# A change to a kernel

A Trainium2 kernel in Tile for eight cores. Each change is traced through the code before it is run; then its result is given, and at the end why.

## The inputs

From the reference program:

~~~python
D_MODEL = 1024
BATCH = 1
SEQ = 1024
DEPTH = 1
CHUNK = 64
Q_BLOCK = 2 * CHUNK
D_MIX = D_MODEL
ATTN_HEADS = 8
HEAD_DIM = 64
D_ATTN = ATTN_HEADS * HEAD_DIM
D_CONV = D_MIX - D_ATTN
CONV_WIDTH = 3
N_EXPERTS = 32
TOP_K = 4
D_EXPERT = D_MODEL
SWIGLU_LIMIT = 7.0
SWIGLU_ALPHA = 1.702
MOE_BLOCK = 128
N_MOD = 6
EPS = 1e-6
SPLITS = (D_ATTN, 2 * D_ATTN, 3 * D_ATTN, 3 * D_ATTN + ATTN_HEADS,
          3 * D_ATTN + ATTN_HEADS + D_CONV, 3 * D_ATTN + ATTN_HEADS + 2 * D_CONV)
D_IN_PROJ = 3 * D_ATTN + ATTN_HEADS + 3 * D_CONV
kernel_name = "hybrid_fox_shortconv_moe_adaln"
_drawn_inputs = setup_float32
def setup_float32(seed: int = 0) -> dict:
    key = jax.random.key(0)
    ks = jax.random.split(key, 20)
    L, D = DEPTH, D_MODEL
    nrm = jax.random.normal
    return {
        "x": nrm(ks[0], (BATCH, SEQ, D), jnp.float32),
        "c": nrm(ks[1], (BATCH, D), jnp.float32),
        "w_ada": nrm(ks[2], (L, D, N_MOD * D), jnp.float32) * (0.5 * D ** -0.5),
        "b_ada": nrm(ks[3], (L, N_MOD * D), jnp.float32) * 0.01,
        "norm1_w": 1.0 + 0.1 * nrm(ks[4], (L, D), jnp.float32),
        "w_in": nrm(ks[5], (L, D, D_IN_PROJ), jnp.float32) * D ** -0.5,
        "b_forget": 3.0 + 0.5 * nrm(ks[6], (L, ATTN_HEADS), jnp.float32),
        "q_norm_w": 1.0 + 0.1 * nrm(ks[7], (L, HEAD_DIM), jnp.float32),
        "k_norm_w": 1.0 + 0.1 * nrm(ks[8], (L, HEAD_DIM), jnp.float32),
        "conv_w": nrm(ks[9], (L, CONV_WIDTH, D_CONV), jnp.float32) * CONV_WIDTH ** -0.5,
        "attn_out_norm_w": 1.0 + 0.1 * nrm(ks[10], (L, D_ATTN), jnp.float32),
        "conv_out_norm_w": 1.0 + 0.1 * nrm(ks[11], (L, D_CONV), jnp.float32),
        "w_out": nrm(ks[12], (L, D_MIX, D), jnp.float32) * D_MIX ** -0.5,
        "norm2_w": 1.0 + 0.1 * nrm(ks[13], (L, D), jnp.float32),
        "w_router": nrm(ks[14], (L, D, N_EXPERTS), jnp.float32) * D ** -0.5,
        "b_router": nrm(ks[15], (L, N_EXPERTS), jnp.float32) * 0.01,
        "w_gate_up": nrm(ks[16], (L, N_EXPERTS, D, 2 * D_EXPERT), jnp.float32) * D ** -0.5,
        "b_gate_up": nrm(ks[17], (L, N_EXPERTS, 2 * D_EXPERT), jnp.float32) * 0.01,
        "w_down": nrm(ks[18], (L, N_EXPERTS, D_EXPERT, D), jnp.float32) * D_EXPERT ** -0.5,
        "b_down": nrm(ks[19], (L, N_EXPERTS, D), jnp.float32) * 0.01,
    }
def setup_float32(seed=0):
    import zlib
    import numpy as np
    out = dict(_drawn_inputs(seed))
    spreads = {}
    factors = {'b_ada': 3.027,
     'q_norm_w': 3.563,
     'k_norm_w': 3.945,
     'b_router': 6.101,
     'b_gate_up': 29.273,
     'b_down': 35.677}
    for name, (base, spread) in spreads.items():
        noise = np.random.default_rng([zlib.crc32(name.encode()), seed]).standard_normal(out[name].shape)
        drawn = base * np.exp(spread * noise) if base else spread * noise
        out[name] = __import__('jax').numpy.asarray(drawn.astype(out[name].dtype))
    for name, factor in factors.items():
        out[name] = (out[name] * factor).astype(out[name].dtype)
    return out
def setup_inputs():
    return {k: jnp.asarray(v).astype(jnp.bfloat16) for k, v in setup_float32(0).items()}
~~~

## The kernel

This version passes the check below. Parts that the changes do not touch are left out, as marked.

~~~python
from contextlib import ExitStack
import concourse.bass as bass
from concourse import dve_ops, mybir
from concourse.kernels.custom_comms.mesh import (
    tile_mesh_allgather_device,
    tile_mesh_alltoall_device,
)
BF = mybir.dt.bfloat16
F32 = mybir.dt.float32
I32 = mybir.dt.int32
ACTF = mybir.ActivationFunctionType
OP = mybir.AluOpType
AX = mybir.AxisListType
# ... lines 14 to 17 left out
NBK = 3
CH = 128 * NBK
NJ = 3
# ... lines 21 to 32 left out
def kernel(tc, ins, outs):
    nc = tc.nc
    V, S, G, T = nc.vector, nc.scalar, nc.gpsimd, nc.tensor
# ... lines 36 to 38 left out
    def dep(a, b):
        tc.add_manual_dep(
            a.ins, b.ins.name,
            mybir.DependencyInfo(mybir.DependencyClass.Sync, mybir.DependencyReason.DATA),
            reason="throttle",
        )
    with es:
        es.enter_context(tc.manual_schedule())
        cp = es.enter_context(tc.sbuf_pool(name="const", bufs=1))
        wp = es.enter_context(tc.sbuf_pool(name="wts", bufs=1))
        pp = es.enter_context(tc.psum_pool(name="ps", bufs=1))
        dp = es.enter_context(tc.tile_pool(name="dr", bufs=1, space=bass.MemoryType.DRAM))
        def ps(name, shape=(128, 512), dt=F32, bufs=8):
            return pp.tile(list(shape), dt, name=name, tag="ps", bufs=bufs)
# ... lines 53 to 55 left out
        pw = pW.__enter__()
        wout = pw.tile([128, 8, 1024], BF, name="wout")
        pO = tc.sbuf_pool(name="pO", bufs=1)
        po_ = pO.__enter__()
        xT = po_.tile([128, 8, 1024], BF, name="xT")
        wpj = po_.tile([128, 8, 392], BF, name="wpj")
        wps = po_.tile([128, 8, 392], BF, name="wps")
# ... lines 63 to 66 left out
        def xload(t):
            xt.append(pa.tile([128, 1024], BF, name=f"x{t}", tag="xt", bufs=5))
            nc.sync.dma_start(out=xt[t][:], in_=x[0, t * 128:(t + 1) * 128, :])
        c8 = cp.tile([8, 128], BF, name="c8")
        vA = cp.tile([14, 128], BF, name="vA")
        vB = cp.tile([16, 128], BF, name="vB")
        vC = cp.tile([96, 128], BF, name="vC")
        vD = cp.tile([2, 64], BF, name="vD")
        def rows(dst, src, eng=nc.scalar):
            return eng.dma_start(out=dst, in_=src.rearrange("o (k p) -> (o k) p", p=128))
# ... lines 77 to 82 stand in the diff
        for t in range(5):
            xload(t)
        ident = cp.tile([128, 128], BF, name="ident")
        G.memset(ident[:], 1.0)
        G.affine_select(out=ident[:], in_=ident[:], pattern=[[-1, 128]], compare_op=OP.is_equal, fill=0.0, base=0, channel_multiplier=1)
        ones = cp.tile([128, 128], BF, name="ones")
        V.memset(ones[:], 1.0)
# ... lines 90 to 92 left out
        G.memset(u_inc[:], 1.0)
        G.affine_select(out=u_inc[:], in_=u_inc[:], pattern=[[1, 128]], compare_op=OP.is_ge, fill=0.0, base=0, channel_multiplier=-1)
        mask_qk = cp.tile([128, 128], BF, name="mask_qk")
        G.memset(mask_qk[:], 0.0)
        G.affine_select(out=mask_qk[:], in_=mask_qk[:], pattern=[[-1, 128]], compare_op=OP.is_ge, fill=-30000.0, base=0, channel_multiplier=1)
        mask_kq = cp.tile([128, 128], BF, name="mask_kq")
        G.memset(mask_kq[:], 0.0)
        G.affine_select(out=mask_kq[:], in_=mask_kq[:], pattern=[[1, 128]], compare_op=OP.is_ge, fill=-30000.0, base=0, channel_multiplier=-1)
# ... lines 101 to 113 left out
        iota_q = cp.tile([128, 128], BF, name="iota_q")
# ... lines 115 to 131 left out
        def rsqrt(dst, src, n, scale):
            nt_n[0] += 1
            i = nt_n[0]
            v = cp.tile([128, n], F32, name=f"nv_{i}")
            a = cp.tile([128, n], F32, name=f"na_{i}")
            V.tensor_scalar(v[:], src, 0.5 * scale, 0.5 * EPS, OP.mult, OP.add)
            V.tensor_scalar(dst.bitcast(I32), v[:].bitcast(I32), -0.5, float(0x5F3759DF - 0x400000), OP.mult, OP.add)
            for _ in range(2):
                if n == 1:
                    V.scalar_tensor_tensor(a[:], dst, v[:], dst, OP.mult, OP.mult)
                else:
                    V.tensor_tensor(a[:], dst, dst, OP.mult)
                    V.tensor_tensor(a[:], a[:], v[:], OP.mult)
                V.scalar_tensor_tensor(dst, a[:], 1.5, dst, OP.subtract, OP.mult)
        def cols(src, n, m, name):
            p = ps("pvec", (128, 128), BF)
            T.transpose(p[0:m, 0:n], src, ident[0:n, 0:n])
            d = cp.tile([m, n], F32, name=name)
            V.tensor_copy(out=d[:], in_=p[0:m, 0:n])
            return d
        cpz = ps("pc", (128, 8), BF)
        T.transpose(cpz[:], c8[:], ident[0:8, 0:8])
        sil = cp.tile([128, 8], BF, name="sil")
        ce = cp.tile([128, 8], F32, name="ce")
        S.activation(ce[:], cpz[:], ACTF.Exp, scale=-1.0)
        V.tensor_scalar(ce[:], ce[:], 1.0, None, OP.add)
# ... lines 158 to 163 stand in the diff
                T.matmul(mps[:, j:j + 1], lhsT=wada[:, k, j * 128:(j + 1) * 128], rhs=sil[:, k:k + 1], start=(k == 0), stop=(k == 7), skip_group_check=True)
        modsh = cp.tile([128, 6], F32, name="modsh")
        V.tensor_tensor(modsh[:], mps[:], vtA[:, 8:14], OP.add)
        moda = cp.tile([128, 8, 6], F32, name="moda")
# ... lines 168 to 173 stand in the diff
            junk = pa.tile([128, 1024], BF, name="junk", tag=f"junk{t in (2, 4, 6)}", bufs=1)
            p = ps("pxt", (128, 8, 128), BF)
            for k in range(8):
                T.transpose(p[:, k, :], xt[t][:, k * 128:(k + 1) * 128], ident[:])
            if t in (2, 4, 6):
                V.scalar_tensor_tensor(junk[:], xt[t][:], 1.0, xt[t][:], OP.mult, OP.mult, accum_out=ss[:, t:t + 1])
            else:
                S.activation(junk[:], xt[t][:], ACTF.Square, accum_out=ss[:, t:t + 1])
# ... lines 182 to 193 stand in the diff
        nc.sync.dma_start(out=vD[1:2, :], in_=ins["k_norm_w"][:, :])
# ... lines 195 to 203 stand in the diff
        rows(vC[64:96, :], ins["b_down"][0], nc.sync)
        brow = cp.tile([1, 32], BF, name="brow")
        nc.sync.dma_start(out=brow[:], in_=ins["b_router"][:, :])
        wr = cp.tile([128, 8, 32], BF, name="wr")
        nc.sync.dma_start(out=wr[:], in_=ins["w_router"][0].rearrange("(k p) n -> p k n", p=128))
# ... lines 209 to 228 stand in the diff
                    hs = slice(h * 1024, (h + 1) * 1024)
                    pf(wgu[e][k][:, hs], gsrc(e, k)[:, hs])
            for k in dk:
                pf(wdn[e][k][:, :], dsrc(e, k))
        wosrc = ins["w_out"][0].rearrange("(k p) n -> p k n", p=128)
        for k in range(8):
            pf(wout[:, k, :], wosrc[:, k, :])
        load_expert(0)
        zt = pw.tile([128, 1024], BF, name="zt")
        G.memset(zt[:], 0.0)
# ... lines 239 to 271 stand in the diff
            S.activation(sq[:, 2 * hh:2 * hh + 2, :], qkv[:, 2 * hh:2 * hh + 2, 0:128], ACTF.Square)
            if hh:
                hp = slice(2 * hh - 2, 2 * hh)
# ... lines 275 to 287 stand in the diff
        rsqrt(rq[:].rearrange("p a b -> p (a b)"), ssq[:].rearrange("p a b -> p (a b)"), 16, 1.0 / 64)
        qtok = pb.tile([128, 8, 66], BF, name="qtok")
        ktok = pb.tile([128, 8, 66], BF, name="ktok")
        vaug = pb.tile([128, 8, 65], BF, name="vaug")
        G.memset(qtok[:, :, 64:66], 1.0)
        G.memset(vaug[:, :, 64:65], 1.0)
        G.tensor_copy(out=vaug[:, :, 0:64], in_=qkv[:, :, 128:192])
# ... lines 295 to 307 stand in the diff
        def conv_proj(hh):
            pv = ps("pc2", (128, 2, 256))
            for t in range(2):
                tt = 2 * hh + t
                for k in range(8):
                    T.matmul(pv[:, t, 0:192], lhsT=xT[:, k, tt * 128:(tt + 1) * 128], rhs=wps[:, k, 193:385], start=(k == 0), stop=(k == 7), skip_group_check=True)
            for t in range(2):
                tt = 2 * hh + t
                S.activation(cv[:, tt, :], pv[:, t, 0:192], ACTF.Copy, scale=rs[:, tt:tt + 1])
# ... lines 317 to 330 stand in the diff
        V.tensor_scalar(qaug[:, 0:512], pqf[:, 0:512], qkw[:], None, OP.mult)
        S.activation(qaug[:, 512:1024], pqf[:, 512:1024], ACTF.Copy, scale=qkw[:])
        pk = ps("pk", (128, 8, 128), BF)
        pkf = pk[0:66].rearrange("p a b -> p (a b)")
        for t in range(8):
            T.transpose(pk[0:66, t, :], ktok[:, t, :], ident[:])
        S.copy(kaug[:, 512:1024], pkf[:, 512:1024])
        V.tensor_copy(out=kaug[:, 0:512], in_=pkf[:, 0:512])
        zc = pb.tile([128, 8, 64], BF, name="zc")
        zw = [pb.tile([128, 8, 64], BF, name=f"zw{j}") for j in range(3)]
        def conv_elem():
            G.tensor_tensor(cv[:, :, 64:192], cv[:, :, 64:192], bias[:, 257:385].unsqueeze(1).broadcast_to([128, 8, 128]), OP.add)
            G.tensor_tensor(zc[:], cv[:, :, 64:128], cv[:, :, 128:192], OP.mult)
# ... lines 344 to 379 stand in the diff
        def warm(n):
            pw_ = ps("pwarm")
            for _ in range(n):
                T.matmul(pw_[:], lhsT=ones[:], rhs=g1b[:, 0:512], start=True, stop=True)
        m2 = cp.tile([128, 4, 2], F32, name="m2")
        mx = cp.tile([128, 8], F32, name="mx")
        dgm = pb.tile([128, 8, 128], BF, name="dgm", tag="sq")
        dgmf = dgm[:].rearrange("p a b -> p (a b)")
        ptA = pb.tile([128, 2688], BF, name="ptA", tag="at")
        pt = [ptA[:, 0:1024], ptA[:, 1024:1920], ptA[:, 1920:2688]] + [pb.tile([128, 1024 - 128 * j], BF, name=f"pt{j}")[:] for j in range(3, 8)]
        send = pb.tile([128, 8, 64], BF, name="send")
# ... lines 391 to 402 left out
        def mkdiag(c):
            hs = slice(4 * c, 4 * c + 4)
# ... lines 405 to 408 left out
        def pass2(c):
            for j in range(8):
                q0 = max(j * 128, c * 512)
                q1 = (c + 1) * 512
                if q0 >= q1:
                    continue
                w = q1 - q0
                p = ps("ps2")
                diag = q0 == j * 128
                T.matmul(p[:, 0:w], lhsT=kaug[0:64, j * 128:(j + 1) * 128], rhs=qaug[0:64, q0:q1], start=True, stop=False, skip_group_check=True)
                T.matmul(p[:, 0:w], lhsT=ones[:], rhs=dgmf[:, q0:q1], start=False, stop=not diag, skip_group_check=True)
                if diag:
                    T.matmul(p[:, 0:128], lhsT=ident[:], rhs=mask_kq[:], start=False, stop=True, skip_group_check=True)
                S.activation(pt[j][:, q0 - 128 * j:q1 - 128 * j], p[:, 0:w], ACTF.Exp, bias=ncum[:, j:j + 1])
        def pvmm(c):
            po = ps("po", (128, 4, 128))
            for t in range(4):
                i = 4 * c + t
                for j in range(i + 1):
                    T.matmul(po[:, t, 0:65], lhsT=pt[j][:, (i - j) * 128:(i - j + 1) * 128], rhs=vaug[:, j, :], start=(j == 0), stop=(j == i), skip_group_check=True)
            rl = cp.tile([128, 4], F32, name="rl", tag="rl", bufs=2)
            V.reciprocal(rl[:], po[:, :, 64])
            V.tensor_tensor(send[:, 4 * c:4 * c + 4, :], po[:, :, 0:64], rl[:].unsqueeze(2).broadcast_to([128, 4, 64]), OP.mult)
        for i in range(4):
# ... lines 433 to 448 stand in the diff
        T.matmul(py[:, 1:8, :], lhsT=xs1m[:], rhs=zw[1][:, 0:7, :], start=False, stop=False, skip_group_check=True)
        T.matmul(py[:, 1:8, :], lhsT=xs2m[:], rhs=zw[0][:, 0:7, :], start=False, stop=True, skip_group_check=True)
        V.tensor_tensor(sendc[:], py[:], cv[:, :, 0:64], OP.mult)
        tile_mesh_alltoall_device(tc, recc[:], sendc[:], replica_groups=RG)
# ... lines 453 to 459 stand in the diff
        pL3 = es.enter_context(tc.sbuf_pool(name="pL3", bufs=1, reuse_waits="tile"))
        wgu[2] = [pL3.tile([128, 2048], BF, name=f"wgu2_{k}")[:] for k in range(8)]
        load_slabs(2, range(8), ())
        pP = tc.sbuf_pool(name="post", bufs=1)
        pp_ = pP.__enter__()
        ss2 = cp.tile([128, 2], F32, name="ss2")
        r2 = cp.tile([128, 2], F32, name="r2")
        j2 = pp_.tile([128, 8, 64], BF, name="j2")
        mxT = pp_.tile([128, 8, 128], BF, name="mxT")
        for a, src in ((1, recc), (0, rec)):
            pmx = ps("pmx", (128, 4, 128), BF)
            for b in range(4):
                T.transpose(pmx[:, b, :], src[:].rearrange("p a b -> p (a b)")[:, 128 * b:128 * b + 128], ident[:])
            if a == 0:
                S.activation(j2[:], src[:], ACTF.Square, accum_out=ss2[:, 0:1])
            for b in range(4):
                i = 4 * a + b
                V.tensor_scalar(mxT[:, i, :], pmx[:, b, :], vtB[:, 8 + i:9 + i], None, OP.mult)
# ... lines 478 to 486 stand in the diff
        for a, dst in ((1, pwc), (0, pwa)):
            for h in range(2):
                hs = slice(h * 512, (h + 1) * 512)
                dst[h] = ps(f"pw{a}{h}")
                for k in range(4):
                    T.matmul(dst[h][:], lhsT=mxT[:, 4 * a + k, :], rhs=wout[:, 4 * a + k, hs], start=(k == 0), stop=(k == 3))
        for h in range(2):
            hs = slice(h * 512, (h + 1) * 512)
            V.scalar_tensor_tensor(x1[:, hs], pwc[h][:], r2[:, 1:2], xown[:, hs], OP.mult, OP.add)
        for h in range(2):
            hs = slice(h * 512, (h + 1) * 512)
# ... lines 498 to 517 left out
        V.tensor_copy(out=v4[:, 0:4], in_=v8[:, 0:4])
# ... lines 519 to 522 left out
        wsend = cp.tile([128, 8, 16], F32, name="wsend")
        msk = cp.tile([128, 32], BF, name="msk")
        h2 = pp_.tile([128, 1024], BF, name="h2")
        h2f = [pp_.tile([128, 512], F32, name=f"h2f{h}") for h in range(2)]
        V.tensor_scalar(msk[:], lgr[:], 1e38, None, OP.is_ge)
        ex = cp.tile([128, 32], F32, name="ex")
        S.activation(ex[:], lg[:], ACTF.Exp, bias=nv1[:])
        S.activation(dmy[:], ex[:, 0:1], ACTF.Silu)
        ppl = ps("ppl", (128, 2, 32))
# ... lines 532 to 543 stand in the diff
            hs = slice(h * 512, (h + 1) * 512)
# ... lines 545 to 553 stand in the diff
        mp = es.enter_context(tc.sbuf_pool(name="moe", bufs=1, reuse_waits="tile"))
        wdn[2] = [pL.tile([128, 1024], BF, name=f"wdn2_{k}")[:] for k in range(8)]
        load_slabs(2, (), range(8))
        tot = cp.tile([128, 4, 8], F32, name="tot")
# ... lines 558 to 591 stand in the diff
            V.tensor_scalar(vals[:, :, 0, :], asel, iota_p[:], None, OP.mult)
            for v, srcv in ((1, iota_r[:]), (2, whi[:, e, :]), (3, wlo[:, e, :])):
                V.tensor_tensor(vals[:, :, v, :], asel, srcv.unsqueeze(2).broadcast_to([128, 8, NB9]), OP.mult)
            pidx = ps("pidx", (128, 5, NB9))
            for r in range(8):
                T.matmul(pidx[:].rearrange("p a b -> p (a b)"), lhsT=oh[:, r, :], rhs=vals[:, r, :, :].rearrange("p a b -> p (a b)"), start=(r == 0), stop=(r == 7))
            tb = cp.tile([128, 5, NB9], F32, name=f"tb{e}")
            V.tensor_copy(out=tb[:], in_=pidx[:])
            tok = cp.tile([128, NB9], F32, name=f"tok{e}")
            V.tensor_tensor(tok[:], tb[:, 0, :], tb[:, 1, :], OP.add)
            gi = cp.tile([128, NB9], I32, name=f"gidx{e}")
            V.tensor_copy(out=gi[:], in_=tok[:])
            rw = cp.tile([128, NB9], F32, name=f"roww{e}")
            V.tensor_tensor(rw[:], tb[:, 2, :], tb[:, 3, :], OP.add)
            sf = cp.tile([128, NB9], F32, name=f"sf{e}")
            V.tensor_scalar(sf[:], tb[:, 4, :], -1.0, 1.0, OP.mult, OP.add)
            si = cp.tile([128, NB9], I32, name=f"sidx{e}")
            V.scalar_tensor_tensor(si[:], sf[:], dump[:], tok[:], OP.mult, OP.add)
# ... lines 610 to 616 stand in the diff
        ub = [mp.tile([128, CH], BF, name=f"ub{i}") for i in range(2)]
        G.memset(yT[:], 0.0)
        bc1024 = nc.gpsimd.to_reg(1023)
        bc1152 = nc.gpsimd.to_reg(1151)
        def gather(e, j):
            xgs = []
            for b in range(NBK):
                i = NBK * j + b
                xg = mp.tile([128, 1024], BF, name="xg", tag="xg", bufs=3)
                G.indirect_dma_start(out=xg[:], out_offset=None, in_=hg[:], in_offset=bass.IndirectOffsetOnAxis(ap=gidx[e][:, i:i + 1], axis=0), bounds_check=bc1024, oob_is_err=False)
                xgs.append(xg)
            return xgs
        def spread(e, xgs, br):
            XT = XTb[e % 2]
            for b in br:
                p = ps("pxg", (128, 8, 128), BF)
                for k in range(8):
                    T.transpose(p[:, k, :], xgs[b][:, k * 128:(k + 1) * 128], ident[:])
                if b == 1:
                    V.tensor_copy(out=XT[:, :, b * 128:(b + 1) * 128], in_=p[:])
                else:
                    S.copy(XT[:, :, b * 128:(b + 1) * 128], p[:])
        def regs(e, j):
            shp = []
            for eng, E in ((T, ET.PE), (S, ET.Activation), (V, ET.DVE)):
                ci = 4 + 4 * j + e
                v = nc.values_load(cnti[0:1, ci:ci + 1], engines=[E], min_val=1, max_val=CH, skip_runtime_bounds_check_because="the counts are clamped to 1..CH before they are stored")
                r = eng.shape_register(4 * j + e)
                eng.move_shape([r], [[(1, v)]])
                shp.append(r)
            return shp
        def gateup(e, shp, hr):
            rp, ra, rv = shp
            XT = XTb[e % 2]
            for h in hr:
                pg_ = ps("pgate")
                pu_ = ps("pup")
                for k in range(8):
                    T.matmul(pg_[:, 0:CH].shape_from_register(rp), lhsT=wgu[e][k][:, h * 128:(h + 1) * 128], rhs=XT[:, k, :].shape_from_register(rp), start=(k == 0), stop=(k == 7))
                for k in range(8):
                    T.matmul(pu_[:, 0:CH].shape_from_register(rp), lhsT=wgu[e][k][:, 1024 + h * 128:1024 + (h + 1) * 128], rhs=XT[:, k, :].shape_from_register(rp), start=(k == 0), stop=(k == 7))
                s_ = sb[h % 2]
                u_ = ub[h % 2]
                gc = 16 * e + h
                V.tensor_scalar(s_[:].shape_from_register(rv), pg_[:, 0:CH].shape_from_register(rv), vtC[:, gc:gc + 1], 7.0, OP.add, OP.min)
                S.activation(s_[:].shape_from_register(ra), s_[:].shape_from_register(ra), ACTF.Silu, scale=1.702)
                V.tensor_scalar(u_[:].shape_from_register(rv), pu_[:, 0:CH].shape_from_register(rv), bu1[:, gc + 8:gc + 9], -6.0, OP.add, OP.max)
                V.tensor_scalar(u_[:].shape_from_register(rv), u_[:].shape_from_register(rv), 8.0, None, OP.min)
                V.custom_op(dve_ops.TENSOR_MUL_SAT, out=act[:, h, :].shape_from_register(rv), in0=u_[:].shape_from_register(rv), in1=s_[:].shape_from_register(rv), s0=3e38, s1=-3e38)
        def down(e, shp):
            rp, ra, rv = shp
            for d in range(8):
                p = ps("pdn")
                for h in range(8):
                    T.matmul(p[:, 0:CH].shape_from_register(rp), lhsT=wdn[e][h][:, d * 128:(d + 1) * 128], rhs=act[:, h, :].shape_from_register(rp), start=(h == 0), stop=(h == 7))
                bd = 64 + 8 * e + d
                S.activation(yT[:, d, :].shape_from_register(ra), p[:, 0:CH].shape_from_register(ra), ACTF.Identity, bias=vtC[:, bd:bd + 1], scale=1.0 / 1.702)
        def scatter(e, j):
            for b in range(NBK):
                i = NBK * j + b
                p = ps("pyt", (128, 8, 128), BF)
                for d in range(8):
                    T.transpose(p[:, d, :], yT[:, d, b * 128:(b + 1) * 128], ident[:])
                yr = mp.tile([128, 1024], BF, name="yr", tag="yr", bufs=3)
                if b == 1:
                    S.activation(yr[:], p[:].rearrange("p a b -> p (a b)"), ACTF.Copy, scale=roww[e][:, i:i + 1])
                else:
# ... lines 684 to 719 stand in the diff
        for h in range(2):
            hs = slice(h * 512, (h + 1) * 512)
            p = ps("pcmb")
            for r in range(8):
# ... lines 724 to 730 stand in the diff
~~~

## The check

Each version is built for the chip and then run in the instruction-level simulator with its race detector on. The run must end, and the outputs must be finite and agree with the reference within bounds. A version can fail by a data race, a semaphore race, a deadlock, NaN or inf, wrong values, a read of memory that it has not written, or a refusal by the build. The simulator fills memory that was never written with NaN and refuses most reads of bytes that still belong to an earlier tile. Tile gives a tile its slot at its first write; tiles of one tag take their slots in the order in which the code first writes them, while other ready work may be reordered; a deadlock over slots is found when the kernel is built.

## Change 1, to the kernel above

~~~diff
--- before.py
+++ after.py
@@ -77,6 +77,9 @@
         rows(c8[:], ins["c"][:, :])
         rows(vA[8:14, :], ins["b_ada"][:, :])
         rows(vA[0:8, :], ins["norm1_w"][:, :])
+        rows(vB[0:8, :], ins["norm2_w"][:, :])
+        rows(vB[8:12, :], ins["attn_out_norm_w"][:, :])
+        rows(vB[12:16, :], ins["conv_out_norm_w"][:, :])
         wada_src = ins["w_ada"][0].rearrange("(k p) n -> p k n", p=128)
         for h in range(4):
             nc.sync.dma_start(out=wada[:, 2 * h:2 * h + 2, :], in_=wada_src[:, 2 * h:2 * h + 2, :])
@@ -158,6 +161,7 @@
         V.reciprocal(ce[:], ce[:])
         V.tensor_tensor(sil[:], cpz[:], ce[:], OP.mult)
         vtA = cols(vA[:], 14, 128, "vtA")
+        vtB = cols(vB[:], 16, 128, "vtB")
         mps = ps("mps", (128, 6))
         for j in range(6):
             for k in range(8):
@@ -168,6 +172,9 @@
         tile_mesh_allgather_device(tc, moda[:], modsh[:], "R p f -> S p R f", replica_groups=RG)
         mod = moda[:].rearrange("p a b -> p (a b)")
         sh1, sc1, g1, sh2, sc2, g2 = (mod[:, 8 * i:8 * i + 8] for i in range(6))
+        a1 = cp.tile([128, 8], F32, name="a1")
+        a2 = cp.tile([128, 8], F32, name="a2")
+        v16 = cp.tile([128, 56], BF, name="v16")
         ss = cp.tile([128, 8], F32, name="ss")
         rs = cp.tile([128, 8], F32, name="rs")
         for t in range(8):
@@ -182,12 +189,20 @@
             V.tensor_copy(out=xT[:, :, t * 128:(t + 1) * 128], in_=p[:])
             if t < 3:
                 xload(t + 5)
-        rsqrt(rs[:], ss[:], 8, 1.0 / 1024)
+            if t == 5:
+                V.scalar_tensor_tensor(a1[:], sc1, 1.0, vtA[:, 0:8], OP.add, OP.mult)
+                V.scalar_tensor_tensor(a2[:], sc2, 1.0, vtB[:, 0:8], OP.add, OP.mult)
+                V.tensor_copy(out=v16[:, 0:48], in_=mod)
+                V.tensor_copy(out=v16[:, 48:56], in_=a2[:])
         pid = nc.sync.partition_id()
         win = ins["w_in"][0].rearrange("(k p) n -> p k n", p=128)
-        for c0, off in ((0, 0), (64, 512), (128, 1024), (193, 1544), (257, 2056), (321, 2568)):
+        def win_load(c0, off):
             nc.sync.dma_start(out=wpj[:, :, c0:c0 + 64], in_=win[:, :, bass.ds(pid * 64 + off, 64)])
+        for c0, off in ((0, 0), (64, 512), (128, 1024)):
+            win_load(c0, off)
         nc.sync.dma_start(out=wpj[:, :, 192:193], in_=win[:, :, bass.ds(pid + 1536, 1)], allow_slow_non_contiguous=True)
+        for c0, off in ((193, 1544), (257, 2056), (321, 2568)):
+            win_load(c0, off)
         bf_b = cp.tile([128, 1], BF, name="bf_b")
         nc.sync.dma_start(out=bf_b[:], in_=ins["b_forget"][:, :].broadcast_to([128, 1]))
         nc.sync.dma_start(out=vD[0:1, :], in_=ins["q_norm_w"][:, :])
@@ -195,9 +210,6 @@
         cwb = cp.tile([128, 3, 64], BF, name="cwb")
         for j in range(3):
             nc.sync.dma_start(out=cwb[:, j, :], in_=ins["conv_w"][0, j:j + 1, :].broadcast_to([128, 64]))
-        rows(vB[0:8, :], ins["norm2_w"][:, :], nc.sync)
-        rows(vB[8:12, :], ins["attn_out_norm_w"][:, :], nc.sync)
-        rows(vB[12:16, :], ins["conv_out_norm_w"][:, :], nc.sync)
         xown = pw.tile([128, 1024], BF, name="xown")
         nc.sync.dma_start(out=xown[:], in_=x[0, bass.ds(pid * 128, 128), :])
         rows(vC[0:64, :], ins["b_gate_up"][0], nc.sync)
@@ -209,20 +221,23 @@
         hist = []
         def pf(dst, src):
             d = nc.sync.dma_start(out=dst, in_=src)
-            if len(hist) >= 4:
-                dep(d, hist[-4])
+            if len(hist) >= 3:
+                dep(d, hist[-3])
             hist.append(d)
         def gsrc(e, k):
             return ins["w_gate_up"][0, e, k * 128:(k + 1) * 128, :]
         def dsrc(e, k):
             return ins["w_down"][0, e, k * 128:(k + 1) * 128, :]
         wgu, wdn = {}, {}
-        def load_expert(e):
-            g_ = wp.tile([128, 8, 2048], BF, name=f"wgu{e}", tag="wgu", bufs=2)
-            d_ = wp.tile([128, 8, 1024], BF, name=f"wdn{e}", tag="wdn", bufs=2)
-            wgu[e] = [g_[:, k, :] for k in range(8)]
-            wdn[e] = [d_[:, k, :] for k in range(8)]
-            load_slabs(e, range(8), range(8))
+        def load_expert(e, wgu_only=False, wdn_only=False):
+            if not wdn_only:
+                g_ = wp.tile([128, 8, 2048], BF, name=f"wgu{e}", tag="wgu", bufs=2)
+                wgu[e] = [g_[:, k, :] for k in range(8)]
+                load_slabs(e, range(8), ())
+            if not wgu_only:
+                d_ = wp.tile([128, 8, 1024], BF, name=f"wdn{e}", tag="wdn", bufs=2)
+                wdn[e] = [d_[:, k, :] for k in range(8)]
+                load_slabs(e, (), range(8))
         def load_slabs(e, gk, dk):
             for k in gk:
                 for h in range(2):
@@ -239,33 +254,55 @@
         for b in range(9):
             pf(acc[b * 128:(b + 1) * 128, :], zt[:])
         load_expert(1)
-        a1 = cp.tile([128, 8], F32, name="a1")
-        V.scalar_tensor_tensor(a1[:], sc1, 1.0, vtA[:, 0:8], OP.add, OP.mult)
-        shb = po_.tile([128, 8, 128], BF, name="shb")
-        G.tensor_copy(out=shb[:], in_=sh1.unsqueeze(2).broadcast_to([128, 8, 128]))
-        for k in range(8):
-            if k % 2:
-                S.activation(wps[:, k, 0:385], wpj[:, k, 0:385], ACTF.Copy, scale=a1[:, k:k + 1])
-            else:
-                V.tensor_scalar(wps[:, k, 0:385], wpj[:, k, 0:385], a1[:, k:k + 1], None, OP.mult)
+        def bcast(c0, o, eng):
+            for h in range(2):
+                p = ps("pb", (128, 4, 128))
+                for k in range(4):
+                    c = c0 + 4 * h + k
+                    T.matmul(p[:, k, :], lhsT=v16[:, c:c + 1].broadcast_to([128, 128]), rhs=ident[:], start=True, stop=True, skip_group_check=True)
+                eng(o[:, h * 512:(h + 1) * 512], p[:].rearrange("p a b -> p (a b)"))
+        def vcopy(o, i):
+            V.tensor_copy(out=o, in_=i)
+        g1b = pw.tile([128, 1024], BF, name="g1b")
+        a2b = pw.tile([128, 1024], BF, name="a2b")
+        sh2b = pw.tile([128, 1024], BF, name="sh2b")
+        g2b = cp.tile([128, 1024], BF, name="g2b")
+        def scale_w(c0, c1):
+            for k in range(8):
+                if k % 2:
+                    S.activation(wps[:, k, c0:c1], wpj[:, k, c0:c1], ACTF.Copy, scale=a1[:, k:k + 1])
+                else:
+                    V.tensor_scalar(wps[:, k, c0:c1], wpj[:, k, c0:c1], a1[:, k:k + 1], None, OP.mult)
+        bias = po_.tile([128, 385], F32, name="bias")
+        def bias_mm(c0, c1):
+            p = ps("pbias")
+            for k in range(8):
+                T.matmul(p[:, 0:c1 - c0], lhsT=v16[:, k:k + 1].broadcast_to([128, 128]), rhs=wpj[:, k, c0:c1], start=(k == 0), stop=(k == 7))
+            S.copy(bias[:, c0:c1], p[:, 0:c1 - c0])
+        bcast(16, g1b, S.copy)
+        scale_w(0, 193)
+        rsqrt(rs[:], ss[:], 8, 1.0 / 1024)
+        bias_mm(0, 193)
+        bcast(48, a2b, vcopy)
+        bcast(24, sh2b, S.copy)
+        bcast(40, g2b, vcopy)
         pA.__exit__(None, None, None)
         pB = tc.sbuf_pool(name="pB", bufs=1)
         pb = pB.__enter__()
-        bias = pb.tile([128, 385], F32, name="bias")
         qkv = pb.tile([128, 8, 193], F32, name="qkv", tag="at")
         sq = pb.tile([128, 8, 128], BF, name="sq", tag="sq")
         ssq = cp.tile([128, 8, 2], F32, name="ssq")
+        dmy = cp.tile([128, 1], F32, name="dmy")
         for hh in range(4):
             pv = ps("pv", (128, 2, 256))
             for t in range(2):
                 tt = 2 * hh + t
                 for k in range(8):
                     T.matmul(pv[:, t, 0:193], lhsT=xT[:, k, tt * 128:(tt + 1) * 128], rhs=wps[:, k, 0:193], start=(k == 0), stop=(k == 7), skip_group_check=True)
-            if hh == 0:
-                pbias = ps("pbias")
-                for k in range(8):
-                    T.matmul(pbias[:, 0:385], lhsT=shb[:, k, :], rhs=wpj[:, k, 0:385], start=(k == 0), stop=(k == 7))
-                S.copy(bias[:], pbias[:, 0:385])
+            if hh == 1:
+                scale_w(193, 385)
+            if hh == 2:
+                bias_mm(193, 385)
             for t in range(2):
                 tt = 2 * hh + t
                 V.scalar_tensor_tensor(qkv[:, tt, :], pv[:, t, 0:193], rs[:, tt:tt + 1], bias[:, 0:193], OP.mult, OP.add)
@@ -275,13 +312,10 @@
                 V.tensor_reduce(ssq[:, hp, :].rearrange("p a b -> p (a b)"), sq[:, hp, :].rearrange("p a (g d) -> p (a g) d", d=64), AX.X, OP.add)
         zf = cp.tile([128, 8], F32, name="zf")
         lf = cp.tile([128, 8], F32, name="lf")
-        za = cp.tile([128, 8], F32, name="za")
         bf32 = cp.tile([128, 1], F32, name="bf32")
         V.tensor_copy(out=bf32[:], in_=bf_b[:])
-        V.tensor_scalar(zf[:], qkv[:, :, 192], bf32[:], None, OP.add)
-        V.scalar_tensor_tensor(za[:], zf[:], -1.0, zf[:], OP.mult, OP.min)
-        S.activation(za[:], za[:], ACTF.Exp)
-        S.activation(za[:], za[:], ACTF.Ln, bias=1.0)
+        V.tensor_scalar(zf[:], qkv[:, :, 192], bf32[:], -1.0, OP.add, OP.mult)
+        S.activation(lf[:], zf[:], ACTF.Softplus)
         hp = slice(6, 8)
         V.tensor_reduce(ssq[:, hp, :].rearrange("p a b -> p (a b)"), sq[:, hp, :].rearrange("p a (g d) -> p (a g) d", d=64), AX.X, OP.add)
         rq = cp.tile([128, 8, 2], F32, name="rq")
@@ -295,13 +329,11 @@
         vtD = cols(vD[:], 2, 64, "vtD")
         V.tensor_scalar(qkw[0:64, :], vtD[:, 0:1], vtD[:, 1:2], 0.125, OP.mult, OP.mult)
         V.tensor_tensor(qtok[:, :, 0:64], qkv[:, :, 0:64], rq[:, :, 0:1].broadcast_to([128, 8, 64]), OP.mult)
-        V.scalar_tensor_tensor(lf[:], zf[:], 0.0, za[:], OP.min, OP.subtract)
         lfp = cp.tile([128, 8], F32, name="lfp")
         V.tensor_tensor_scan(lfp[:], ones32[:, 0:8], lf[:], 0.0, OP.mult, OP.add)
         V.tensor_tensor(ktok[:, :, 0:64], qkv[:, :, 64:128], rq[:, :, 1:2].broadcast_to([128, 8, 64]), OP.mult)
         V.tensor_tensor(lfp[:], lfp[:], lf[:], OP.subtract)
         ncum = cp.tile([128, 8], F32, name="ncum")
-        dmy = cp.tile([128, 1], F32, name="dmy")
         kaug = pb.tile([66, 1024], BF, name="kaug")
         qaug = pb.tile([66, 1024], BF, name="qaug")
         cv = pb.tile([128, 8, 192], BF, name="cv")
@@ -317,14 +349,14 @@
         conv_proj(0)
         conv_proj(1)
         conv_proj(2)
-        S.activation(dmy[:], za[:, 0:1], ACTF.Exp)
+        S.activation(dmy[:], lf[:, 0:1], ACTF.Exp)
         pq = ps("pq", (128, 8, 128), BF)
         for t in range(8):
             T.transpose(pq[0:66, t, :], qtok[:, t, :], ident[:])
         pcum = ps("pcum", (128, 8))
         T.matmul(pcum[:], lhsT=u_inc[:], rhs=lf[:], start=True, stop=False)
         T.matmul(pcum[:], lhsT=ones32[:], rhs=lfp[:], start=False, stop=True)
-        V.tensor_scalar(ncum[:], pcum[:], -1.0, None, OP.mult)
+        V.tensor_copy(out=ncum[:], in_=pcum[:])
         V.tensor_copy(out=ktok[:, :, 64], in_=ncum[:])
         V.tensor_tensor(ktok[:, :, 65], ncum[:], ktok[:, :, 64], OP.subtract)
         pqf = pq[0:66].rearrange("p a b -> p (a b)")
@@ -344,36 +376,16 @@
             for j in range(3):
                 G.tensor_tensor(zw[j][:], zc[:], cwb[:, j:j + 1, :].broadcast_to([128, 8, 64]), OP.mult)
             G.tensor_tensor(cv[:, :, 0:64], cv[:, :, 0:64], bias[:, 193:257].unsqueeze(1).broadcast_to([128, 8, 64]), OP.add)
-        vtB = cols(vB[:], 16, 128, "vtB")
-        vtC = cols(vC[:], 96, 128, "vtC")
-        a2 = cp.tile([128, 8], F32, name="a2")
-        V.scalar_tensor_tensor(a2[:], sc2, 1.0, vtB[:, 0:8], OP.add, OP.mult)
+        wr2 = cp.tile([128, 8, 32], BF, name="wr2")
+        rbias = cp.tile([128, 32], F32, name="rbias")
         bu1 = cp.tile([128, 64], F32, name="bu1")
-        V.tensor_scalar(bu1[:], vtC[:, 0:64], 1.0, None, OP.add)
-        def bcast(vec, pool, name):
-            d = pw.tile([128, 8, 128], BF, name="bd", tag="bd", bufs=1)
-            G.tensor_tensor(d[:], ident[:].unsqueeze(1).broadcast_to([128, 8, 128]), vec.unsqueeze(2).broadcast_to([128, 8, 128]), OP.mult)
-            df = d[:].rearrange("p a b -> p (a b)")
-            o = pool.tile([128, 1024], BF, name=name)
-            for h in range(2):
-                p = ps("pb")
-                T.matmul(p[:], lhsT=ones[:], rhs=df[:, h * 512:(h + 1) * 512], start=True, stop=True)
-                S.copy(o[:, h * 512:(h + 1) * 512], p[:])
-            return o
-        g1b = bcast(g1, pw, "g1b")
-        a2b = bcast(a2[:], pw, "a2b")
-        sh2b = bcast(sh2, pw, "sh2b")
-        g2b = bcast(g2, cp, "g2b")
-        wr2 = cp.tile([128, 8, 32], BF, name="wr2")
-        G.tensor_tensor(wr2[:], wr[:], a2[:].unsqueeze(2).broadcast_to([128, 8, 32]), OP.mult)
-        sh2k = pw.tile([128, 8, 128], BF, name="sh2k", tag="bd", bufs=1)
-        G.tensor_copy(out=sh2k[:], in_=sh2.unsqueeze(2).broadcast_to([128, 8, 128]))
-        prb = ps("prb", (128, 32))
-        for k in range(8):
-            T.matmul(prb[:], lhsT=sh2k[:, k, :], rhs=wr[:, k, :], start=(k == 0), stop=False)
-        T.matmul(prb[:], lhsT=ones[0:1, :], rhs=brow[:], start=False, stop=True)
-        rbias = cp.tile([128, 32], F32, name="rbias")
-        S.copy(rbias[:], prb[:])
+        def router_bias():
+            prb = ps("prb", (128, 32))
+            for k in range(8):
+                T.matmul(prb[:], lhsT=v16[:, 24 + k:25 + k].broadcast_to([128, 128]), rhs=wr[:, k, :], start=(k == 0), stop=False)
+            T.matmul(prb[:], lhsT=ones[0:1, :], rhs=brow[:], start=False, stop=True)
+            S.copy(rbias[:], prb[:])
+            G.tensor_tensor(wr2[:], wr[:], a2[:].unsqueeze(2).broadcast_to([128, 8, 32]), OP.mult)
         def wout_scale(kr):
             for k in kr:
                 G.tensor_tensor(wout[:, k, :], wout[:, k, :], g1b[:], OP.mult)
@@ -433,16 +445,17 @@
             pass1(i)
         mkdiag(0)
         conv_proj(3)
+        wout_scale(range(0, 3))
         conv_elem()
-        wout_scale(range(0, 4))
+        wout_scale(range(3, 8))
         pass1(4)
         pass1(5)
         pass2(0)
         pass1(6)
         pass1(7)
         mkdiag(1)
+        pass2(1)
         py = ps("py", (128, 8, 64))
-        pass2(1)
         T.matmul(py[:], lhsT=ident[:], rhs=zw[2][:], start=True, stop=False, skip_group_check=True)
         T.matmul(py[:], lhsT=sh1m[:], rhs=zw[1][:], start=False, stop=False, skip_group_check=True)
         T.matmul(py[:], lhsT=sh2m[:], rhs=zw[0][:], start=False, stop=False, skip_group_check=True)
@@ -453,7 +466,9 @@
         pvmm(0)
         pvmm(1)
         tile_mesh_alltoall_device(tc, rec[:], send[:], replica_groups=RG)
-        wout_scale(range(4, 8))
+        router_bias()
+        vtC = cols(vC[:], 96, 128, "vtC")
+        V.tensor_scalar(bu1[:], vtC[:, 0:64], 1.0, None, OP.add)
         warm(14)
         pB.__exit__(None, None, None)
         pO.__exit__(None, None, None)
@@ -478,9 +493,9 @@
             if a == 1:
                 S.activation(j2[:], src[:], ACTF.Square, accum_out=ss2[:, 1:2])
         rsqrt(r2[:], ss2[:], 2, 1.0 / 512)
-        x1 = cp.tile([128, 1024], F32, name="x1")
+        x1 = pp_.tile([128, 1024], F32, name="x1")
         s3 = cp.tile([128, 2], F32, name="s3")
-        x1b = pp_.tile([128, 1024], BF, name="x1b")
+        x1b = cp.tile([128, 1024], BF, name="x1b")
         j3 = pp_.tile([128, 1024], BF, name="j3")
         h2T = pp_.tile([128, 8, 128], BF, name="h2T")
         pwa, pwc = {}, {}
@@ -532,12 +547,13 @@
         T.matmul(ppl[:, 0, :], lhsT=u_str[:], rhs=msk[:], start=True, stop=True, skip_group_check=True)
         T.matmul(ppl[:, 1, :], lhsT=ones[:], rhs=msk[:], start=True, stop=True, skip_group_check=True)
         wsum = cp.tile([128, 1], F32, name="wsum")
-        V.scalar_tensor_tensor(ex[:], ex[:], 1.0, msk[:], OP.mult, OP.mult, accum_out=wsum[:])
+        exm = cp.tile([128, 32], F32, name="exm")
+        V.scalar_tensor_tensor(exm[:], ex[:], 1.0, msk[:], OP.mult, OP.mult, accum_out=wsum[:])
         V.tensor_copy(out=wsend[:, :, 4:8], in_=msk[:].rearrange("p (s e) -> p s e", e=4))
         V.reciprocal(wsum[:], wsum[:])
         V.tensor_copy(out=wsend[:, :, 8:12], in_=ppl[:, 0, :].rearrange("p (s e) -> p s e", e=4))
         V.tensor_copy(out=wsend[:, :, 12:16], in_=ppl[:, 1, :].rearrange("p (s e) -> p s e", e=4))
-        V.tensor_scalar(wsend[:, :, 0:4], ex[:].rearrange("p (s e) -> p s e", e=4), wsum[:], None, OP.mult)
+        V.tensor_scalar(wsend[:, :, 0:4], exm[:].rearrange("p (s e) -> p s e", e=4), wsum[:], None, OP.mult)
         wrec = cp.tile([128, 8, 16], F32, name="wrec")
         tile_mesh_alltoall_device(tc, wrec[:], wsend[:], replica_groups=RG)
         for h in range(2):
@@ -545,9 +561,6 @@
             V.scalar_tensor_tensor(h2f[h][:], x1b[:, hs], r3[:], a2b[:, hs], OP.mult, OP.mult)
             V.tensor_tensor(h2[:, hs], h2f[h][:], sh2b[:, hs], OP.add)
         tile_mesh_allgather_device(tc, hg[:], h2[:], "R p f -> S (R p) f", replica_groups=RG)
-        for h in range(2):
-            hs = slice(h * 512, (h + 1) * 512)
-            V.scalar_tensor_tensor(x1[:, hs], pwa[h][:], r2[:, 0:1], x1[:, hs], OP.mult, OP.add)
         pP.__exit__(None, None, None)
         pW.__exit__(None, None, None)
         pL = es.enter_context(tc.sbuf_pool(name="pL", bufs=1, side="right", reuse_waits="tile"))
@@ -558,34 +571,36 @@
         V.tensor_copy(out=tot[:], in_=wrec[:, :, 12:16].rearrange("p r e -> p e r"))
         inc = cp.tile([128, 4, 8], F32, name="inc")
         V.tensor_tensor_scan(inc[:].rearrange("p a b -> p (a b)"), segm[:].rearrange("p a b -> p (a b)"), tot[:].rearrange("p a b -> p (a b)"), 0.0, OP.mult, OP.add)
-        cnt = cp.tile([128, 4 + 4 * NJ], F32, name="cnt")
-        V.tensor_copy(out=cnt[:, 0:4], in_=inc[:, :, 7])
-        for j in range(NJ):
-            V.tensor_scalar(cnt[:, 4 + 4 * j:8 + 4 * j], cnt[:, 0:4], -float(CH * j), 1.0, OP.add, OP.max)
-        cnti = cp.tile([128, 4 + 4 * NJ], I32, name="cnti")
-        V.tensor_scalar(cnt[:, 4:4 + 4 * NJ], cnt[:, 4:4 + 4 * NJ], float(CH), None, OP.min)
-        V.tensor_copy(out=cnti[:], in_=cnt[:])
         pos = cp.tile([128, 4, 8], F32, name="pos")
-        V.tensor_tensor(pos[:], inc[:], tot[:], OP.subtract)
-        V.tensor_tensor(pos[:], pos[:], wrec[:, :, 8:12].rearrange("p r e -> p e r"), OP.add)
         qf = cp.tile([128, 4, 8], BF, name="qf")
         bf = cp.tile([128, 4, 8], F32, name="bfk")
         bi = cp.tile([128, 4, 8], I32, name="bi")
-        V.tensor_scalar(bi[:], pos[:], -63.5, 1.0 / 128, OP.add, OP.mult)
-        V.tensor_copy(out=bf[:], in_=bi[:])
-        V.scalar_tensor_tensor(qf[:], bf[:], -128.0, pos[:], OP.mult, OP.add)
         bfb = cp.tile([128, 4, 8], BF, name="bfb")
-        V.tensor_scalar(bf[:], bf[:], 100.0, None, OP.add)
-        V.scalar_tensor_tensor(bfb[:], wrec[:, :, 4:8].rearrange("p r e -> p e r"), -100.0, bf[:], OP.mult, OP.add)
         whi = cp.tile([128, 4, 8], BF, name="whi")
         wlo = cp.tile([128, 4, 8], BF, name="wlo")
         wkv = wrec[:, :, 0:4].rearrange("p r e -> p e r")
         V.tensor_copy(out=whi[:], in_=wkv)
+        V.tensor_tensor(pos[:], inc[:], tot[:], OP.subtract)
         V.tensor_tensor(wlo[:], wkv, whi[:], OP.subtract)
+        V.tensor_tensor(pos[:], pos[:], wrec[:, :, 8:12].rearrange("p r e -> p e r"), OP.add)
+        V.tensor_scalar(bi[:], pos[:], -63.5, 1.0 / 128, OP.add, OP.mult)
+        V.tensor_copy(out=bf[:], in_=bi[:])
+        V.scalar_tensor_tensor(qf[:], bf[:], -128.0, pos[:], OP.mult, OP.add)
+        V.tensor_scalar(bf[:], bf[:], 100.0, None, OP.add)
+        V.scalar_tensor_tensor(bfb[:], wrec[:, :, 4:8].rearrange("p r e -> p e r"), -100.0, bf[:], OP.mult, OP.add)
+        cnt = cp.tile([128, 5 + 4 * NJ], F32, name="cnt")
+        cnti = cp.tile([128, 5 + 4 * NJ], I32, name="cnti")
+        def counts():
+            V.tensor_copy(out=cnt[:, 0:4], in_=inc[:, :, 7])
+            for j in range(NJ):
+                V.tensor_scalar(cnt[:, 4 + 4 * j:8 + 4 * j], cnt[:, 0:4], -float(CH * j), 1.0, OP.add, OP.max)
+            V.tensor_reduce(cnt[:, 4 + 4 * NJ:], cnt[:, 0:4], AX.X, OP.max)
+            V.tensor_scalar(cnt[:, 4:4 + 4 * NJ], cnt[:, 4:4 + 4 * NJ], float(CH), None, OP.min)
+            V.tensor_copy(out=cnti[:], in_=cnt[:])
         gidx, sidx, roww = [], [], []
         def table(e):
             oh = mp.tile([128, 8, 128], BF, name="oh", tag="yr", bufs=3)
-            V.tensor_tensor(oh[:], iota_q[:].unsqueeze(1).broadcast_to([128, 8, 128]), qf[:, e, :].unsqueeze(2).broadcast_to([128, 8, 128]), OP.is_equal)
+            (G if e >= 2 else V).tensor_tensor(oh[:], iota_q[:].unsqueeze(1).broadcast_to([128, 8, 128]), qf[:, e, :].unsqueeze(2).broadcast_to([128, 8, 128]), OP.is_equal)
             vals = mp.tile([128, 8, 5, NB9], BF, name="vals", tag="vals", bufs=2)
             asel = vals[:, :, 4, :]
             V.tensor_tensor(asel, iota_9[:].unsqueeze(1).broadcast_to([128, 8, NB9]), bfb[:, e, :].unsqueeze(2).broadcast_to([128, 8, NB9]), OP.is_equal)
@@ -610,7 +625,7 @@
             gidx.append(gi)
             sidx.append(si)
             roww.append(rw)
-        XTb = [mp.tile([128, 8, CH], BF, name=f"XT{i}") for i in range(2)]
+        XTb = [mp.tile([128, 8, CH], BF, name="XT")] * 2
         act = mp.tile([128, 8, CH], BF, name="act")
         yT = mp.tile([128, 8, CH], BF, name="yT")
         sb = [mp.tile([128, CH], BF, name=f"sb{i}") for i in range(2)]
@@ -684,36 +699,55 @@
                     V.tensor_scalar(yr[:], p[:].rearrange("p a b -> p (a b)"), roww[e][:, i:i + 1], None, OP.mult)
                 G.indirect_dma_start(out=acc[:], out_offset=bass.IndirectOffsetOnAxis(ap=sidx[e][:, i:i + 1], axis=0), in_=yr[:], in_offset=None, bounds_check=bc1152, oob_is_err=True, compute_op=OP.add)
         table(0)
+        counts()
         xgs = gather(0, 0)
         shp = regs(0, 0)
-        for e in range(1, 4):
-            table(e)
+        table(1)
         spread(0, xgs, range(NBK))
+        xgs = gather(1, 0)
+        cmax = nc.values_load(cnti[0:1, 4 + 4 * NJ:5 + 4 * NJ], min_val=0, max_val=1024, skip_runtime_bounds_check_because="a count of the 1024 tokens")
         for e in range(4):
-            if e < 3:
-                xgs = gather(e + 1, 0)
-            gateup(e, shp, range(8))
+            if e == 0:
+                gateup(0, shp, (0, 1))
+                table(2)
+                gateup(0, shp, (2, 3, 4))
+                table(3)
+                gateup(0, shp, (5, 6, 7))
+                load_expert(3, wgu_only=True)
+            else:
+                gateup(e, shp, range(8))
             if e < 3:
                 spread(e + 1, xgs, (0, 1))
             down(e, shp)
+            if e == 0:
+                load_expert(3, wdn_only=True)
             if e < 3:
                 spread(e + 1, xgs, (2,))
                 shp = regs(e + 1, 0)
             scatter(e, 0)
-            ctot = nc.values_load(cnti[0:1, e:e + 1], min_val=0, max_val=1024, skip_runtime_bounds_check_because="a count of the 1024 tokens")
-            def more(j):
-                xo = gather(e, j)
-                spread(e, xo, range(NBK))
-                shj = regs(e, j)
-                gateup(e, shj, range(8))
-                down(e, shj)
-                scatter(e, j)
-            with tc.If(ctot > CH):
-                more(1)
-                with tc.If(ctot > 2 * CH):
-                    more(2)
-            if e == 0:
-                load_expert(3)
+            if e < 2:
+                xgs = gather(e + 2, 0)
+        wgu_o = wp.tile([128, 8, 2048], BF, name="wgu_o", tag="wgu", bufs=2)
+        wdn_o = wp.tile([128, 8, 1024], BF, name="wdn_o", tag="wdn", bufs=2)
+        def more(e, j):
+            xo = gather(e, j)
+            spread(e, xo, range(NBK))
+            shj = regs(e, j)
+            gateup(e, shj, range(8))
+            down(e, shj)
+            scatter(e, j)
+        with tc.If(cmax > CH):
+            for e in range(4):
+                ctot = nc.values_load(cnti[0:1, e:e + 1], min_val=0, max_val=1024, skip_runtime_bounds_check_because="a count of the 1024 tokens")
+                with tc.If(ctot > CH):
+                    for k in range(8):
+                        nc.sync.dma_start(out=wgu_o[:, k, :], in_=gsrc(e, k))
+                        nc.sync.dma_start(out=wdn_o[:, k, :], in_=dsrc(e, k))
+                    wgu[e] = [wgu_o[:, k, :] for k in range(8)]
+                    wdn[e] = [wdn_o[:, k, :] for k in range(8)]
+                    more(e, 1)
+                    with tc.If(ctot > 2 * CH):
+                        more(e, 2)
         part = wp.tile([128, 8, 1024], BF, name="part", tag="wgu", bufs=2)
         tile_mesh_alltoall_device(tc, part[:], acc[0:1024, :], "R (S p) f -> S p R f", replica_groups=RG)
         ob = mp.tile([128, 1024], BF, name="ob", tag="xg", bufs=3)
@@ -724,7 +758,7 @@
                 T.matmul(p[:], lhsT=ident[:], rhs=part[:, r, hs], start=(r == 0), stop=(r == 7))
             of = mp.tile([128, 512], F32, name="of", tag="yr", bufs=3)
             V.tensor_tensor(of[:], p[:], g2b[:, hs], OP.mult)
-            V.tensor_tensor(ob[:, hs], of[:], x1[:, hs], OP.add)
+            V.tensor_tensor(ob[:, hs], of[:], x1b[:, hs], OP.add)
         fin = wp.tile([128, 8, 1024], BF, name="fin", tag="wgu", bufs=2)
         tile_mesh_allgather_device(tc, fin[:], ob[:], "R p f -> S p R f", replica_groups=RG)
         nc.sync.dma_start(out=out[0].rearrange("(r p) f -> p r f", p=128), in_=fin[:])
~~~

### Trace

1. Hunks in order.
   - The `vB` loads move to the scalar queue, and `vtB` is computed before `mps`.
   - `a1`, `a2` and a bf16 `v16` [128,56] are written at `t == 5`.
   - `win_load` reorders the `wpj` loads, and the throttle goes from 4 to 3.
   - `load_expert` is split.
   - `bcast` and `bias_mm` use stride-0 `lhsT` slices of `v16`. `bias` moves to `po_`; `shb`, `bd` and `sh2k` go.
   - Softplus replaces Exp and Ln, with the sign flipped.
   - `router_bias`, `vtC` and `bu1` move later, and the `wout_scale` ranges change.
   - `x1` and `x1b` swap pools, `exm` is new, and the late `x1` update goes.
   - `cnt` grows to 17 columns, and the work moves into `counts()`.
   - `XT` becomes a single buffer; tables and gathers are reordered.
   - Overflow work moves after the loop with `wgu_o` and `wdn_o`. The output adds `x1b`.

2. Who writes `v16`, `a1` and `a2` before they are read? `vB` is filled by three scalar-queue DMAs (rows 0-8, 8-12, 12-16: all 16), and `cols(vB[:], 16, 128, "vtB")` comes after `ident`. `mod` comes from the allgather traced before the loop. At `t == 5`, columns 0:48 copy `mod` and 48:56 copy `a2`, so all 56 are written. No engine has to run a later instruction for that allgather to finish: VectorE waits there holding only the xT copies of t=6 and 7.

3. Is the stride-0 stationary operand right? `lhsT=v16[:, c:c+1].broadcast_to([128, 128])` has 128 partitions and 128 columns of step 0. The Trainium skill's TensorE page gives Fast Weight Load for column steps from -1,023 to 1,024, which includes 0. The product with `ident` is out[m,n] = v16[n,c], the wanted row broadcast. Offsets: g1 at 16, sh2 at 24, g2 at 40, a2 at 48, matching the slices `8 * i`. Four products with `start=True` fill disjoint 128-column parts of one bank (4·128·4 = 2048 bytes). Each start clears bits, not data, and no later matmul accumulates there, so the earlier columns survive.

4. `bias_mm(0, 193)` sums over k `v16[:, k]` (sh1) times unscaled `wpj`: the old `shb` product. `scale_w` writes `wps`, never `wpj`, so nothing is spoiled. Columns 193:385 of `wps` are scaled at hh=1 and their bias made at hh=2. The loop body itself reads only 0:193, and `conv_proj(0)` and `conv_elem` come afterwards. `rsqrt(rs...)` now stands after `scale_w` but before the hh loop, the first printed reader of `rs`. `bias` in `po_` lives until `pO.__exit__`, after `conv_elem`. These reads are covered.

5. Softplus sign. `zf` is now -(q+b), and `lf = softplus(zf)` = -log sigmoid(q+b), the negative of the old `lf`. The old code had `ncum = -pcum`; the new code copies `pcum`, so `ncum` is equal. `lfp` is linear in `lf` and flips alike. `dmy` reads `lf`, which is written. No printed reader of `za` remains; lines 391-408 are left out. Whether the simulator evaluates `ACTF.Softplus` the Trainium skill does not say; its function list is open-ended. This remains a residual doubt.

6. `wout_scale(range(0, 3))` and `range(3, 8)` cover 0..7 before the out-projection, and `g1b` exists by then. `router_bias` reads `wr`, `brow` and `v16[:, 24:32]`. `rbias` and `wr2` are traced before the post pool opens, so before the router lines. `vtC` and `bu1` precede `gateup`. `py` moves past `pass2(1)`, but its first write was already there.

7. Does `x1b` hold the full residual? Its writer lies in left-out lines 498 to 517. The printed `h2f[h][:], x1b[:, hs], r3[:]` uses it as the normalised input, which has to be the complete residual. With `x1b` in `cp`, the final read survives the exit of `pP`. Its bf16 rounding is of the size of `ob`'s own, since `ob` is bf16. `x1` in `pp_` has no printed reader after the exit.

8. Space. `pp_` grows 4096-2048 = 2048 bytes; `cp` loses 2048 there and gains small tiles; `pw` loses the 2048-byte `bd`; `mp` loses one `XT`, 8·384·2 = 6144. `pO` swaps `shb` (2048) for `bias` (1540). The net change is downward.

9. Counts. `cnt` has 5+12 = 17 columns. 0:4 are copied, j=0,1,2 write 4:8, 8:12 and 12:16, and `tensor_reduce(cnt[:, 16:], cnt[:, 0:4])` writes column 16. The clamp covers 4:16 only, so `cmax` stays unclamped. `cnti` is fully written before `regs(0, 0)` and the `cmax` load.

10. Reordered tables. `gather(1, 0)` follows `table(1)`. Tables 2 and 3 run within e=0's gateup, before `gather(2, 0)` at the end of e=0, so the list order 0,1,2,3 holds. The three `xg` slots: gather 0, spread 0, gather 1; e=0 spreads all three blocks, then gather 2; e=1 likewise, then gather 3; e=2 gathers nothing. The `oh` compare on GpSimd has SBUF operands only.

11. Can the single `XT` be overwritten early? `spread(1, xgs, (0, 1))` follows all of `gateup(0)`, and its S and V copies wait for matmuls earlier on TensorE. `down` reads `act`, not `XT`. Block 2 is written before the next gateup, so no cycle and no stale column appear.

12. Slots of tag `wgu`, two: wgu0 and wgu1. wgu3 needs wgu0's last reader, `gateup(0, shp, (5, 6, 7))`, traced just before. `wdn3` waits likewise for `down(0, shp)`. `wgu_o` follows wgu1 (gateup(1)), `part` follows wgu3 (gateup(3)), `fin` follows `wgu_o`. No wait points forward. The overflow used to read `wgu[e]` from within the loop; now each taken branch reloads all eight slabs before `more(e, 1)`, so wgu0's early release is harmless.

13. Can `wgu_o` be read unwritten, as its writes are conditional? Every reader stands in the same `tc.If(ctot > CH)` body, after sixteen DMAs covering k=0..7. A second expert's DMA overwrites after earlier matmuls, a tracked dependency. An average of 1024·4/32 = 128 pairs per expert against CH = 384 makes the branch unlikely to be taken.

14. `exm` is written by the multiply before the normalising read, and `ex` keeps its Silu reader. The throttle distance only orders earlier DMAs before later ones.

15. Weighing: no fault follows. The riskiest access is the reuse of the `wgu` slots, wgu0's for expert 3 and wgu1's for `wgu_o`. It is closed by `gateup(0, shp, (5, 6, 7))` preceding the load, and by the reload inside each overflow branch. Softplus support and the left-out writer of `x1b` are the remaining doubts. The forecast is a pass.

Verdict before the run: it passes the check (chance of passing: 80 in 100).

### Result

The version was refused by the build.

~~~text
AssertionError: tensor_tensor on nc.gpsimd: is_equal with in0 dt.bfloat16, in1 dt.bfloat16 and out dt.bfloat16 has no Pool-engine datapath: with a floating-point out the Pool engine runs only pow, or add, subtract and mult on floating-point inputs (neuron-cc: NCC_IBIR766 "the Pool engine only supports pow/add/subtract/mult for float TensorTensor", or NCC_IXCG966 / NCC_IXCG083 when in0 is a 32- or 64-bit integer); use nc.vector.tensor_tensor
~~~

## Trying a fix

The build refuses a `tensor_tensor` on `nc.gpsimd` whose operation is `is_equal` and whose `in0`, `in1` and `out` are all bfloat16: with a floating-point output the Pool engine runs only pow, add, subtract and mult. The line is `(G if e >= 2 else V).tensor_tensor(oh[:], ...)` in `table(e)`: `iota_q`, `qf` and `oh` are all BF. Tables 0 and 1 take VectorE; `table(2)` is the first call that takes GpSimd. Step 10 of the trace looked only at the memory of the operands, not at the operation. The change brought in the engine choice; before it the line was on `V`. The repair puts the compare on the engine that the message names, VectorE, and may leave the new order of the tables. The other printed `G.tensor_tensor` calls use only mult and add, so none shares the slip.

~~~diff
--- before.py
+++ after.py
@@ -601,5 +601,5 @@
         def table(e):
             oh = mp.tile([128, 8, 128], BF, name="oh", tag="yr", bufs=3)
-            (G if e >= 2 else V).tensor_tensor(oh[:], iota_q[:].unsqueeze(1).broadcast_to([128, 8, 128]), qf[:, e, :].unsqueeze(2).broadcast_to([128, 8, 128]), OP.is_equal)
+            V.tensor_tensor(oh[:], iota_q[:].unsqueeze(1).broadcast_to([128, 8, 128]), qf[:, e, :].unsqueeze(2).broadcast_to([128, 8, 128]), OP.is_equal)
             vals = mp.tile([128, 8, 5, NB9], BF, name="vals", tag="vals", bufs=2)
             asel = vals[:, :, 4, :]
~~~

The compare returns to VectorE, where tables 0 and 1 already run it with the same shapes and types, so the message cannot recur. No tile or slot changes; VectorE only gains two compares between the gate and up steps of expert 0, and they wait on nothing later. The build stopped early, so a second fault may be hidden: Softplus, the overflow branches that load weights, or the space of the moved pools. Chance of passing: 72 in 100.

The patched version passed the check.

The run confirms that the compare on VectorE is accepted and that the check finds no second fault behind it, Softplus included. The overflow branches were built, but nothing printed shows that any expert had more than `CH` pairs, so the pass does not show that the reload code ran. The version was not run on a chip. The patch cures the fault and gives up GpSimd's share of `table(2)` and `table(3)`. The forecast's "between the gate and up steps of expert 0" is wrong: both compares stand between calls of `gateup(0, ...)`, after `(0, 1)` and after `(2, 3, 4)`.

## Why change 1 failed

The rule comes from the build: a Pool `tensor_tensor` with a floating-point output has a datapath for a short list of arithmetic operations, and comparisons are not on it. Before the change the compare stood as `V.tensor_tensor(oh[:], ...)` for every expert, so VectorE protected it.

On a chip. The build refuses this version, so no program exists and nothing reaches a chip.

The trace in hindsight. Step 10 stopped short: "The `oh` compare on GpSimd has SBUF operands only." That sentence is true, but it tests memory reach alone and leaves open whether a Pool `tensor_tensor` takes this operation. The printed line carried the evidence: `OP.is_equal`, with `oh`, `iota_q` and `qf` all declared `BF`. Every other printed `G.tensor_tensor` uses `OP.mult` or `OP.add`, which made this one a new combination to check. The list of accepted operations appears in the build's message, which the trace did not have.

Step 15's "no fault follows" is therefore false; it chose the `wgu` slot reuse as the riskiest access and kept Softplus and `x1b` as the doubts, passing over the moved instruction. Step 5's Softplus doubt is answered for this check: the patched version keeps that line and passes.

Step 2 says that VectorE waits "holding only the xT copies of t=6 and 7"; it also holds the square for t=6 and all later VectorE work. That slip has no bearing on the refusal.

To carry over. When a change moves an elementwise instruction from VectorE to GpSimd, check the ALU operation against the output and input dtypes, besides whether the operands lie in SBUF: by the build's message a `tensor_tensor` there with a floating-point output is limited to pow, or to add, subtract and mult on floating-point inputs.
